# Four-layer token mixer with spatial gating, window pooling and short convolution

A Trainium2 kernel in raw Bass for eight cores, and a series of changes to it. Each change is traced through the code, then its result is given.

The kernel runs twelve passes, one for each of four layers and three token groups, and each pass goes through pool_phase, v_phase, a_phase, c_phase and one output job per tile. PE multiplies the transposed activations hT by weight blocks held in a slot ring that POOL fills by DMA, ACT and DVE evacuate the PSUM banks into scr, vn and mix, and SP issues most of the other loads and stores. Apart from a few explicit waits, every instruction passes through emit, which keeps in a Res the last writer and the readers of each buffer and makes the issuing queue wait on their semaphores. A read waits only for the last writer, a write waits for the writer and all readers, and only PE skips waits on its own semaphore. Banks, scr slots and stats columns are handed out in rotation, and part of the pooling work is queued in later and emitted between other jobs.

## The inputs

The reference program's inputs, by name, type and shape, before any split over the cores:

~~~text
x_prompt: float32 [8, 2048, 1024]
x_sample: float32 [128, 8, 1024]
state_pool: float32 [4, 128, 15, 512]
state_conv: float32 [4, 128, 2, 768]
pre_norm_g: float32 [4, 1024]
w_in: float32 [4, 1024, 6400]
v_norm_g: float32 [4, 768]
w_spatial: float32 [4, 6, 128, 128]
b_spatial: float32 [4, 6, 128]
w_pool_group: float32 [4, 4, 128, 128]
pool_scale: float32 [4, 512]
conv_w: float32 [4, 3, 768]
w_out: float32 [4, 2048, 1024]
post_norm_g: float32 [4, 1024]
~~~

## The kernel

This version passes the check below. Parts that the changes do not touch are left out, as marked.

~~~python
import numpy as np
from contextlib import ExitStack
import concourse.bass as bass
import concourse.mybir as mybir
from concourse.bass_utils import run_bass_kernel_spmd
F32 = mybir.dt.float32
BF16 = mybir.dt.bfloat16
AF = mybir.ActivationFunctionType
ALU = mybir.AluOpType
DEPTH = 4
D = 1024
SEQ = 2048
NCORE = 8
SB = 16
ST = 8
WA, WB, WC = 768, 512, 768
EIN = 6400
EPS = 1e-6
OFF_U, OFF_V, OFF_ZA, OFF_P, OFF_ZB, OFF_XC, OFF_BG, OFF_CG, OFF_ZC = (
    0, 768, 1536, 2304, 2816, 3328, 4096, 4864, 5632)
POOL_W = (2, 4, 8, 16)
GROUPS = [
    ([0, 1, 2, 3, 4, 5], [(0, 3, False), (3, 3, False)]),
    ([6, 7, 8, 9, 10, 11], [(0, 3, False), (3, 3, False)]),
    ([12, 13, 14, 15, 16], [(0, 2, False), (2, 3, True)]),
]
GT = 6
GTOK = GT * 128
NSLOT = 14
NSCR = 10
NX = 4
NHI = 3
NHO = 2
NT = 17
C32_MASKP = 0
C32_MASKS = 1
C32_N = 2
PH = 16
def _host_consts():
# ... lines 40 to 45 left out
    c32[:, C32_MASKS] = ((tp % SB == tt % SB) & (tp // SB <= tt // SB))
    icnt = np.zeros((128, 4, PH), np.float32)
    for gi, w in enumerate(POOL_W):
        icnt[:, gi] = 1.0 / np.minimum(np.arange(PH) + 1, w)
    return (np.ascontiguousarray(cb), np.ascontiguousarray(c32.reshape(128, -1)),
            np.ascontiguousarray(icnt.reshape(128, -1)))
def _w_order():
    out = [(("p", gi), OFF_P + gi * 128, 128) for gi in range(4)]
    out += [("v0", OFF_V, 512), ("v1", OFF_V + 512, 256)]
    for h in range(6):
        out += [(("za", h), OFF_ZA + h * 128, 128), (("u", h), OFF_U + h * 128, 128)]
        if h < 4:
            out.append((("zb", h), OFF_ZB + h * 128, 128))
    for c in range(6):
        for n, o in (("zc", OFF_ZC), ("cg", OFF_CG), ("xc", OFF_XC), ("bg", OFF_BG)):
            out.append(((n, c), o + c * 128, 128))
    return out
W_ORDER = _w_order()
W_READ = []
# ... lines 65 to 70 left out
    def __init__(self):
        self.w = None
        self.r = {}
class Q:
    def __init__(self, h, sem, is_pe=False):
        self.h = h
        self.sem = sem
        self.count = 0
        self.waited = {}
        self.is_pe = is_pe
class DSem:
    def __init__(self, sem, shared=False):
        self.sem = sem
        self.count = 0
        if shared:
            SHARED[id(sem)] = self
SHARED = {}
def toks_of(rs):
    out = []
    for r in rs:
        if r.w is not None:
            out.append(r.w)
        out.extend(r.r.values())
    return out
def emit(q, fn, reads=(), writes=(), dsem=None, extra=()):
    deps = {}
    def add(tok):
        if tok is None:
            return
        s, v = tok
        k = id(s)
        if k in SHARED:
            v = SHARED[k].count
        if k not in deps or deps[k][1] < v:
            deps[k] = (s, v)
    for r in reads:
        add(r.w)
    for w in writes:
        add(w.w)
        for tok in w.r.values():
            add(tok)
    for tok in extra:
        add(tok)
    for k, (s, v) in deps.items():
        if q.is_pe and s is q.sem:
            continue
        if q.waited.get(k, 0) >= v:
            continue
        q.h.wait_ge(s, v)
        q.waited[k] = v
    ins = fn(q.h)
    if dsem is not None:
        dsem.count += 16
        ins.then_inc(dsem.sem, 16)
        tok = (dsem.sem, dsem.count)
    else:
        q.count += 1
        ins.then_inc(q.sem, 1)
        tok = (q.sem, q.count)
    for w in writes:
        w.w = tok
        w.r = {}
    for r in reads:
        k = id(tok[0])
        if k not in r.r or r.r[k][1] < tok[1]:
            r.r[k] = tok
    return tok
def build_nc():
    nc = bass.Bass("TRN2", target_bir_lowering=False)
    def din(name, shape):
        return nc.dram_tensor(name, list(shape), F32, kind="ExternalInput").ap()
    def dout(name, shape):
        return nc.dram_tensor(name, list(shape), F32, kind="ExternalOutput").ap()
# ... lines 144 to 168 left out
    xd = nc.dram_tensor("xd", [NT, 128, D], F32).ap()
    hd = nc.dram_tensor("hd", [NT, 128, D], BF16).ap()
    with ExitStack() as es:
        E = es.enter_context
        def sb(name, shape, dt):
            return E(nc.sbuf_tensor("sb_" + name, list(shape), dt))
        PE = Q(nc.tensor, E(nc.semaphore("s_pe")), is_pe=True)
        ACT = Q(nc.scalar, E(nc.semaphore("s_act")))
        DVE = Q(nc.vector, E(nc.semaphore("s_dve")))
        POOL = Q(nc.gpsimd, E(nc.semaphore("s_pool")))
        SP = Q(nc.sync, E(nc.semaphore("s_sp")))
        all_dsems = []
        def mk_dsem(name, shared=False):
            d = DSem(E(nc.semaphore(name)), shared)
            all_dsems.append(d)
            return d
        ps = E(nc.psum_tensor("ps", [128, 4096], F32))
        bank_res = [Res() for _ in range(8)]
        cstb = sb("cstb", [128, 128], BF16)
        c32 = sb("c32", [128, C32_N, 128], F32)
# ... lines 189 to 195 left out
        histc = sb("histc", [128, 6, 32], F32)
        scarry = sb("scarry", [128, 6, 32], F32)
        ccarry = sb("ccarry", [128, 6, 2], F32)
        pbs = sb("pbs", [128, 4, 23 * SB], F32)
        pbuf = sb("pbuf", [128, 4, PH + GTOK], F32)
        pw = sb("pw", [128, 2, PH + GTOK], F32)
        icnt = sb("icnt", [128, 4, PH], F32)
        stats = sb("stats", [128, 8], F32)
        pre_bc = sb("pre_bc", [128, D], F32)
        post_bc = sb("post_bc", [128, D], F32)
        vg_bc = sb("vg_bc", [128, WA], F32)
        b_bc = sb("b_bc", [128, 2, 768], F32)
        xs = sb("xs", [128, NX, D], F32)
        hin = sb("hin", [128, NHI, D], BF16)
        hout = sb("hout", [128, NHO, D], BF16)
        hT = sb("hT", [128, 8, GTOK], BF16)
        mix = sb("mix", [128, 16, GTOK], BF16)
        vn = sb("vn", [128, GT, WA], BF16)
        wout = sb("wout", [128, 16, D], BF16)
        ring = sb("ring", [128, NSLOT * 1024], BF16)
        scr = sb("scr", [128, NSCR, 512], F32)
        R = {n: Res() for n in (
            "c32", "neghalf", "czero", "wmt", "bdt", "wpg", "pscale", "convw", "histc",
            "scarry", "ccarry", "icnt", "pre_bc", "post_bc", "vg_bc", "b_bc", "cid")}
        R_pbs = [Res() for _ in range(4)]
        R_pbuf = [Res() for _ in range(4)]
        R_pw = [Res(), Res()]
        R_xs = [Res() for _ in range(NX)]
        R_hin = [Res() for _ in range(NHI)]
        R_hout = [Res() for _ in range(NHO)]
        R_xd = [Res() for _ in range(NT)]
        R_hd = [Res() for _ in range(NT)]
        R_hT = [Res() for _ in range(GT)]
        R_mix = [[Res() for _ in range(2)] for _ in range(16)]
        R_vn = [Res() for _ in range(GT)]
        R_scr = [Res() for _ in range(NSCR)]
        R_stat = [Res() for _ in range(8)]
        R_wout = [Res() for _ in range(4)]
        d_setup = mk_dsem("d_setup", True)
        d_setup_sw = mk_dsem("d_setup_sw", True)
        d_cid = mk_dsem("d_cid")
        d_xs = [mk_dsem(f"d_xs{j}") for j in range(NX)]
        d_hT = [mk_dsem(f"d_hT{j}") for j in range(GT)]
        d_hout = [mk_dsem(f"d_hout{j}") for j in range(NHO)]
        d_par = {n: mk_dsem("d_" + n) for n in ("pre", "post", "vg", "b", "pbs", "histc")}
        d_pw = [mk_dsem(f"d_pw{j}") for j in range(2)]
        d_vs = mk_dsem("d_vs")
        d_nsp = mk_dsem("d_nsp", True)
        d_nsc = mk_dsem("d_nsc", True)
        d_wout = [mk_dsem(f"d_wout{i}") for i in range(4)]
        d_ring = [mk_dsem(f"d_r{i}") for i in range(16)]
        st_bank = [0]
        def alloc_banks(n=1):
            p = st_bank[0]
            if n == 2 and p % 2 == 1:
                p += 1
            if p + n > 8:
                p = 0
            st_bank[0] = p + n
            return p
        st_scr = [0]
        def alloc_scr(n=1):
            p = st_scr[0]
            if p + n > NSCR:
                p = 0
            st_scr[0] = p + n
            return p
        st_stat = [0]
        def alloc_stat():
            p = st_stat[0]
            st_stat[0] = (p + 1) % 8
            return p
        def bank(b, n=512):
            return ps[:, 512 * b:512 * b + n]
# ... lines 270 to 273 left out
        class WAlloc:
            pass
        def ring_try_alloc():
            if not pending:
                return False
            item = pending[0]
            n = item["slots"]
            pos = ring_state["pos"]
            if pos + n > NSLOT:
                if any(slot_owner[s] is not None for s in range(pos, NSLOT)):
                    return False
                pos = 0
            if any(slot_owner[s] is not None for s in range(pos, pos + n)):
                return False
            pending.pop(0)
            a = item["alloc"]
            a.slots = list(range(pos, pos + n))
            a.res = [slot_res[s] for s in a.slots]
            for s in a.slots:
                slot_owner[s] = a
            ring_state["pos"] = pos + n
            idx = ring_state["n"]
            ring_state["n"] += 1
            ds = d_ring[idx % 16]
            prev_tok = (ds.sem, ds.count) if ds.count > 0 else None
            ncols = item["ncols"]
            view = ring[:, pos * 1024:pos * 1024 + 8 * ncols].rearrange("p (k e) -> p k e", k=8)
            a.ap = view
            src = w_in[item["l"]][:, 8 * item["r0"]:8 * (item["r0"] + ncols)]
            flat = ring[:, pos * 1024:pos * 1024 + 8 * ncols]
            emit(POOL, lambda g: g.dma_start(out=flat, in_=src), writes=a.res, dsem=ds,
                 extra=[prev_tok] if prev_tok else [])
            return True
        def pump():
            while ring_try_alloc():
                pass
        def release(a):
            for s in a.slots:
                slot_owner[s] = None
            pump()
        def need(a):
            guard = 0
            while not hasattr(a, "slots"):
                assert ring_try_alloc(), "weight ring deadlock (increase NSLOT)"
                guard += 1
                assert guard < 100
            return a
        pass_list = [(g, l) for l in range(DEPTH) for g in range(len(GROUPS))]
        wsched = {}
        for (g, l) in pass_list:
# ... lines 324 to 328 left out
            wsched[(g, l)] = d
        def act(out, in_, func, reads, writes, scale=1.0, accum=None):
            kw = {}
            if accum is not None:
                kw["accum_out"] = accum
            return emit(ACT, lambda a: a.activation(out=out, in_=in_, func=func, scale=scale, **kw),
                        reads=reads, writes=writes)
        def dve_tt(out, in0, in1, op, reads, writes):
            return emit(DVE, lambda v: v.tensor_tensor(out=out, in0=in0, in1=in1, op=op),
                        reads=reads, writes=writes)
        def dve_stt(out, in0, scalar, in1, op0, op1, reads, writes):
            return emit(DVE, lambda v: v.scalar_tensor_tensor(out=out, in0=in0, scalar=scalar, in1=in1,
                                                              op0=op0, op1=op1),
                        reads=reads, writes=writes)
        def dve_copy(out, in_, reads, writes):
            return emit(DVE, lambda v: v.tensor_copy(out, in_), reads=reads, writes=writes)
        def rstd_from(si):
            col = stats[:, si:si + 1]
            emit(POOL, lambda g: g.tensor_scalar(out=col, in0=col, scalar1=EPS, scalar2=None, op0=ALU.add),
                 reads=[R_stat[si]], writes=[R_stat[si]])
            emit(POOL, lambda g: g.tensor_tensor(out=col, in0=col, in1=neghalf[:], op=ALU.pow),
                 reads=[R_stat[si], R["neghalf"]], writes=[R_stat[si]])
            return col
        st_rot = {"xs": 0, "hin": 0, "hout": 0}
        def rot(name, n):
            p = st_rot[name]
            st_rot[name] = (p + 1) % n
            return p
        def setup_loads():
            emit(SP, lambda s_: s_.dma_start(out=c32[:].rearrange("p a b -> p (a b)"), in_=cst32_d),
                 writes=[R["c32"]], dsem=d_setup)
            emit(SP, lambda s_: s_.dma_start(out=pscale[:], in_=pscale_d), writes=[R["pscale"]], dsem=d_setup)
            emit(SP, lambda s_: s_.dma_start(out=convw[:], in_=convw_d), writes=[R["convw"]], dsem=d_setup)
            emit(SP, lambda s_: s_.dma_start(out=icnt[:].rearrange("p a b -> p (a b)"), in_=icnt_d),
                 writes=[R["icnt"]], dsem=d_setup)
        def setup_pool():
            emit(POOL, lambda g_: g_.dma_start(out=cstb[:], in_=cstb_d), writes=[R["cid"]], dsem=d_cid)
            emit(POOL, lambda g_: g_.memset(neghalf[:], -0.5), writes=[R["neghalf"]])
            emit(POOL, lambda g_: g_.memset(czero[:], 0.0), writes=[R["czero"]])
            for gi in range(4):
                emit(DVE, lambda v_, gi=gi: v_.memset(pbuf[:, gi, 0:PH], 0.0), writes=[R_pbuf[gi]])
        def warm_up():
            act(stats[:, 0:1], czero[:, 0:1], AF.Square, reads=[R["czero"]], writes=[R_stat[0]])
            emit(DVE, lambda v_: v_.memset(mix[:, 0, 0:512], 0.0), writes=R_mix[0])
            def fill(pe):
                for _ in range(24):
                    ins = pe.matmul(bank(7), lhsT=mix[:, 0, 0:128], rhs=mix[:, 0, 0:512], start=True, stop=True)
                return ins
            emit(PE, fill, reads=R_mix[0], writes=[bank_res[7]])
        def setup_wpg():
            emit(POOL, lambda g_: g_.dma_start(out=wpg[:], in_=w_pg.rearrange("l g d e -> d (l g) e")),
                 writes=[R["wpg"]], dsem=d_setup_sw)
        def stage_spatial(src, i):
            emit(SP, lambda q: q.dma_start(out=pw[:, i, 0:768], in_=src), writes=[R_pw[i]], dsem=d_pw[i])
        def mask_spatial(dst, dname, i, mask):
            dve_tt(dst[:], pw[:, i, 0:768].rearrange("p (a b) -> p a b", a=6),
                   c32[:, mask, :].unsqueeze(1).to_broadcast([128, 6, 128]), ALU.mult,
                   reads=[R_pw[i], R["c32"]], writes=[R[dname]])
        def load_sample_layer(l):
            emit(SP, lambda q: q.dma_start(out=pbs[:, :, 0:15 * SB],
                                           in_=sp_in[l].rearrange("p (g t) -> p g t", g=4)),
                 writes=R_pbs, dsem=d_par["pbs"])
            emit(SP, lambda q: q.dma_start(out=histc[:].rearrange("p c k -> p (c k)"), in_=sc_in[l]),
                 writes=[R["histc"]], dsem=d_par["histc"])
        def load_pre(l, q=SP):
            emit(q, lambda q: q.dma_start(out=pre_bc[:], in_=pre_g[l]), writes=[R["pre_bc"]], dsem=d_par["pre"])
        def load_post(l):
            emit(SP, lambda q: q.dma_start(out=post_bc[:], in_=post_g[l]), writes=[R["post_bc"]], dsem=d_par["post"])
        def load_vg(l):
            emit(SP, lambda q: q.dma_start(out=vg_bc[:], in_=v_g[l]), writes=[R["vg_bc"]], dsem=d_par["vg"])
        def load_b(l):
            emit(SP, lambda q: q.dma_start(out=b_bc[:].rearrange("p a b -> p (a b)"), in_=b_sp[l]),
                 writes=[R["b_bc"]], dsem=d_par["b"])
        def wout_piece(l, k):
            src = w_out[l].rearrange("p (k d) -> p k d", k=16)
            q4 = k // 4
            ex = toks_of([R_wout[q4]]) if k % 4 == 0 else []
            emit(POOL, lambda q: q.dma_start(out=wout[:, k, :], in_=src[:, k, :]), dsem=d_wout[q4], extra=ex)
            if k % 4 == 3:
                R_wout[q4].w = (d_wout[q4].sem, d_wout[q4].count)
                R_wout[q4].r = {}
        def load_x(l, t, q=SP):
            s = rot("xs", NX)
            if l == 0:
                src = x_s if t == 16 else x_p[t * 128:(t + 1) * 128, :]
                rd = []
            else:
                src = xd[t]
                rd = [R_xd[t]]
            emit(q, lambda q_: q_.dma_start(out=xs[:, s, :], in_=src), reads=rd, writes=[R_xs[s]], dsem=d_xs[s])
            return s
        def load_hT(j, t):
            emit(SP, lambda q: q.dma_start_transpose(out=hT[:, :, j * 128:(j + 1) * 128], in_=hd[t]),
                 reads=[R_hd[t]], writes=[R_hT[j]], dsem=d_hT[j])
        def norm_rows(s, dst, R_dst):
            si = alloc_stat()
            ju = alloc_scr()
            act(scr[:, ju, :].bitcast(BF16), xs[:, s, :], AF.Square, reads=[R_xs[s]],
                writes=[R_scr[ju], R_stat[si]], scale=float(D) ** -0.5, accum=stats[:, si:si + 1])
            rs = rstd_from(si)
            dve_stt(dst, xs[:, s, :], rs, pre_bc[:], ALU.mult, ALU.mult,
                    reads=[R_xs[s], R_stat[si], R["pre_bc"]], writes=[R_dst])
        def norm_to_hd(s, t):
            o = rot("hout", NHO)
            norm_rows(s, hout[:, o, :], R_hout[o])
            emit(SP, lambda q: q.dma_start(out=hd[t], in_=hout[:, o, :]), reads=[R_hout[o]], writes=[R_hd[t]],
                 dsem=d_hout[o])
        def t_job(j, s):
            b = alloc_banks()
            pb = bank(b).bitcast(BF16)
            def tr(pe):
                for k in range(8):
                    ins = pe.transpose(out=pb[:, k * 128:(k + 1) * 128], in_=hin[:, s, k * 128:(k + 1) * 128],
                                       identity=cstb[:])
                return ins
            emit(PE, tr, reads=[R_hin[s], R["cid"]], writes=[bank_res[b]])
            act(hT[:, :, j * 128:(j + 1) * 128], pb.rearrange("p (k t) -> p k t", k=8), AF.Copy,
                reads=[bank_res[b]], writes=[R_hT[j]])
        def v_job(g, l, j):
            tiles, sts = GROUPS[g]
            nt = len(tiles)
            t = tiles[j]
            W = wsched[(g, l)]
            is_s = (t == 16)
            b = alloc_banks(2)
            def vjob(pe):
                for (c0, n, bo) in ((0, 512, 0), (512, 256, 1)):
                    for k in range(8):
                        ins = pe.matmul(ps[:, 512 * (b + bo):512 * (b + bo) + n],
                                        lhsT=hT[:, k, j * 128:(j + 1) * 128],
                                        rhs=W[f"v{bo}"].ap[:, k, 0:n], start=(k == 0), stop=(k == 7))
                return ins
            emit(PE, vjob, reads=[R_hT[j]] + W["v0"].res + W["v1"].res, writes=[bank_res[b], bank_res[b + 1]])
            vps = ps[:, 512 * b:512 * b + WA]
            si = alloc_stat()
            ju = alloc_scr()
            act(scr[:, ju, :].bitcast(BF16)[:, 0:WA], vps, AF.Square, reads=[bank_res[b], bank_res[b + 1]],
                writes=[R_scr[ju], R_stat[si]], scale=float(WA) ** -0.5, accum=stats[:, si:si + 1])
            rs = rstd_from(si)
            if is_s:
                sv = alloc_scr(2)
                R_sv = [R_scr[sv], R_scr[sv + 1]]
                stg = scr[:, sv:sv + 2, :].rearrange("p a b -> p (a b)")[:, 0:WA]
                dve_stt(stg, vps, rs, vg_bc[:], ALU.mult, ALU.mult,
                        reads=[bank_res[b], bank_res[b + 1], R_stat[si], R["vg_bc"]], writes=R_sv)
                emit(SP, lambda q: q.dma_start(out=vs_o[l], in_=stg), reads=R_sv, dsem=d_vs)
                dve_copy(vn[:, j, :], stg, reads=R_sv, writes=[R_vn[j]])
            else:
                dve_stt(vn[:, j, :], vps, rs, vg_bc[:], ALU.mult, ALU.mult,
                        reads=[bank_res[b], bank_res[b + 1], R_stat[si], R["vg_bc"]], writes=[R_vn[j]])
        def in_job(b, wa, sts_i):
            j0, n, _ = sts_i
            N = n * 128
            def f(pe):
                for k in range(8):
                    ins = pe.matmul(bank(b, N), lhsT=wa.ap[:, k, :], rhs=hT[:, k, j0 * 128:j0 * 128 + N],
                                    start=(k == 0), stop=(k == 7))
                return ins
            emit(PE, f, reads=[R_hT[j0 + jj] for jj in range(n)] + wa.res, writes=[bank_res[b]])
        def np_of(sts_i):
            j0, n, is_s = sts_i
            return (n - 1 if is_s else n) * 128
        def p_job(g, l, gi, si_):
            sti = GROUPS[g][1][si_]
            j0, n, is_s = sti
            b = alloc_banks()
            in_job(b, need(wsched[(g, l)][("p", gi)]), sti)
            Np = np_of(sti)
            act(pbuf[:, gi, PH + j0 * 128:PH + j0 * 128 + Np], bank(b, Np), AF.Copy,
                reads=[bank_res[b]], writes=[R_pbuf[gi]])
            if is_s:
                act(pbs[:, gi, 15 * SB:23 * SB], ps[:, 512 * b + Np:512 * b + Np + 128], AF.Copy,
                    reads=[bank_res[b]], writes=[R_pbs[gi]])
        later = []
        def later_pop(n):
            for _ in range(min(n, len(later))):
                later.pop(0)()
        def window_ops(src, n0, n, step, w, R_src):
            cur, R_cur, off, k = src, R_src, 0, 1
            buf = 0
            while k < w:
                ext = (w - 2 * k) * step
                a = n0 - ext
                ln = n + ext
                o, i0, i1 = (pw[:, buf, 0:ln], cur[:, a - off:a - off + ln],
                             cur[:, a - off - k * step:a - off - k * step + ln])
                later.append(lambda o=o, i0=i0, i1=i1, r_=R_cur, w_=R_pw[buf]:
                             dve_tt(o, i0, i1, ALU.add, reads=[r_], writes=[w_]))
                cur, R_cur, off = pw[:, buf, :], R_pw[buf], a
                buf ^= 1
                k *= 2
            return cur[:, n0 - off:n0 - off + n], R_cur
        def pool_vec(g, l, gi):
            tiles, sts = GROUPS[g]
            w = POOL_W[gi]
            Np = sum(np_of(x) for x in sts)
            dv = mix[:, 6 + gi, :]
            R_d = R_mix[6 + gi]
            src = pbuf[:, gi, :]
            sv, R_s = window_ops(src, PH, Np, 1, w, R_pbuf[gi])
            def tail():
                dve_stt(dv[:, 0:Np], sv, 1.0 / w, src[:, PH:PH + Np], ALU.mult, ALU.subtract,
                        reads=[R_s, R_pbuf[gi]], writes=R_d)
                if tiles[0] == 0:
                    dve_tt(sv[:, 0:PH], sv[:, 0:PH], icnt[:, gi, :], ALU.mult, reads=[R_s, R["icnt"]], writes=[R_s])
                    dve_tt(dv[:, 0:PH], sv[:, 0:PH], src[:, PH:2 * PH], ALU.subtract,
                           reads=[R_s, R_pbuf[gi]], writes=R_d)
                if g < len(GROUPS) - 1:
                    dve_copy(src[:, 0:PH], src[:, Np:Np + PH], reads=[R_pbuf[gi]], writes=[R_pbuf[gi]])
                else:
                    emit(DVE, lambda v_: v_.memset(src[:, 0:PH], 0.0), writes=[R_pbuf[gi]])
            later.append(tail)
            if sts[-1][2]:
                srs = pbs[:, gi, :]
                sv2, R_s2 = window_ops(srs, 15 * SB, 128, SB, w, R_pbs[gi])
                later.append(lambda: dve_stt(dv[:, Np:Np + 128], sv2, 1.0 / w, srs[:, 15 * SB:23 * SB],
                                             ALU.mult, ALU.subtract, reads=[R_s2, R_pbs[gi]], writes=R_d))
        def zb_job(g, l, gi, si_):
            sti = GROUPS[g][1][si_]
            N = sti[1] * 128
            b = alloc_banks()
            in_job(b, need(wsched[(g, l)][("zb", gi)]), sti)
            gz = alloc_scr()
            act(scr[:, gz, 0:N], bank(b, N), AF.Silu, reads=[bank_res[b]], writes=[R_scr[gz]])
            return gz
        def wpg_job(g, l, gi, si_, gz):
            j0, n, _ = GROUPS[g][1][si_]
            N = n * 128
            b = alloc_banks()
            dv = mix[:, 6 + gi, j0 * 128:j0 * 128 + N]
            emit(PE, lambda pe: pe.matmul(bank(b, N), lhsT=wpg[:, l * 4 + gi, :], rhs=dv, start=True, stop=True),
                 reads=[R_mix[6 + gi][si_], R["wpg"]], writes=[bank_res[b]])
            dve_stt(dv, bank(b, N), pscale[:, l * 4 + gi:l * 4 + gi + 1], scr[:, gz, 0:N], ALU.mult, ALU.mult,
                    reads=[bank_res[b], R_scr[gz], R["pscale"]], writes=[R_mix[6 + gi][si_]])
        def pool_state_out(l):
            emit(SP, lambda q: q.dma_start(
                out=nsp_p[l].rearrange("p (a b) -> p a b", a=4), in_=pbuf[:, :, 512:512 + PH]),
                 reads=R_pbuf, dsem=d_nsp)
            emit(SP, lambda q: q.dma_start(out=nsp_s[l].rearrange("p (g t) -> p g t", g=4),
                                           in_=pbs[:, :, 8 * SB:23 * SB]),
                 reads=R_pbs, dsem=d_nsp)
# ... lines 570 to 574 left out
            def ojob(pe):
                for half in range(2):
                    for k in range(16):
                        ins = pe.matmul(bank(b + half), lhsT=mix[:, k, j * 128:(j + 1) * 128],
                                        rhs=wout[:, k, half * 512:(half + 1) * 512],
                                        start=(k == 0), stop=(k == 15))
                return ins
# ... lines 582 to 604 left out
        def conv_state_out(l):
            emit(SP, lambda q: q.dma_start(out=nsc_p[l], in_=ccarry[:].rearrange("p a b -> p (a b)")),
                 reads=[R["ccarry"]], dsem=d_nsc)
            emit(SP, lambda q: q.dma_start(out=nsc_s[l], in_=scarry[:].rearrange("p a b -> p (a b)")),
                 reads=[R["scarry"]], dsem=d_nsc)
        def pool_phase(g, l, order, hook):
            nst = len(GROUPS[g][1])
            done = [0] * 4
            for i, (gi, si_) in enumerate(order):
                p_job(g, l, gi, si_)
                done[gi] += 1
                if done[gi] == nst:
                    release(wsched[(g, l)][("p", gi)])
                    pool_vec(g, l, gi)
                hook(i)
        def v_phase(g, l, hook):
            W = wsched[(g, l)]
            need(W["v0"])
            need(W["v1"])
            for j in range(len(GROUPS[g][0])):
                v_job(g, l, j)
                hook(j)
            release(W["v0"])
            release(W["v1"])
        def a_phase(g, l, hook):
            W = wsched[(g, l)]
            sts = GROUPS[g][1]
            for h in range(6):
                wza = need(W[("za", h)])
                wu = need(W[("u", h)])
                t1s = []
                for si_, sti in enumerate(sts):
                    j0, n, is_s = sti
                    N = n * 128
                    b = alloc_banks()
                    in_job(b, wza, sti)
                    ga = alloc_scr()
                    act(scr[:, ga, 0:N], bank(b, N), AF.Silu, reads=[bank_res[b]], writes=[R_scr[ga]])
                    b = alloc_banks()
                    in_job(b, wu, sti)
                    t1 = alloc_scr()
                    t1s.append(t1)
                    dve_tt(scr[:, t1, 0:N], bank(b, N), scr[:, ga, 0:N], ALU.mult,
                           reads=[bank_res[b], R_scr[ga]], writes=[R_scr[t1]])
                release(wza)
                release(wu)
                for si_, (j0, n, is_s) in enumerate(sts):
                    N = n * 128
                    npr = n - 1 if is_s else n
                    b = alloc_banks()
                    def sjob(pe, b=b, j0=j0, n=n, npr=npr):
                        for jj in range(n):
                            o = ps[:, 512 * b + jj * 128:512 * b + (jj + 1) * 128]
                            rhs = wmt[:, h, :] if jj < npr else bdt[:, h, :]
                            ins = pe.matmul(o, lhsT=vn[:, j0 + jj, h * 128:(h + 1) * 128], rhs=rhs,
                                            start=True, stop=True)
                        return ins
                    emit(PE, sjob, reads=[R_vn[j0 + jj] for jj in range(n)] + [R["wmt"], R["bdt"]],
                         writes=[bank_res[b]])
                    t1 = t1s[si_]
                    sm = alloc_scr()
                    for (c0, m, k) in ((0, npr, 0), (npr, n - npr, 1)):
                        if m == 0:
                            continue
                        bv = b_bc[:, k, h * 128:(h + 1) * 128]
                        o_ = scr[:, sm, c0 * 128:(c0 + m) * 128]
                        i_ = ps[:, 512 * b + c0 * 128:512 * b + (c0 + m) * 128]
                        if m > 1:
                            bv = bv.unsqueeze(1).to_broadcast([128, m, 128])
                            o_ = o_.rearrange("p (n t) -> p n t", n=m)
                            i_ = i_.rearrange("p (n t) -> p n t", n=m)
                        dve_tt(o_, i_, bv, ALU.add, reads=[bank_res[b], R["b_bc"]], writes=[R_scr[sm]])
                    dve_tt(mix[:, h, j0 * 128:j0 * 128 + N], scr[:, sm, 0:N], scr[:, t1, 0:N], ALU.mult,
                           reads=[R_scr[sm], R_scr[t1]], writes=[R_mix[h][si_]])
                later_pop(4 if g == 2 else 2)
                if h < 4:
                    if h == 3:
                        later_pop(len(later))
                    gzs = [zb_job(g, l, h, si_) for si_ in range(len(sts))]
                    release(W[("zb", h)])
                    for si_ in range(len(sts)):
                        wpg_job(g, l, h, si_, gzs[si_])
                hook(h)
        def c_phase(g, l, hook):
            W = wsched[(g, l)]
            sts = GROUPS[g][1]
            for c in range(6):
# ... lines 692 to 697 left out
                for si_, sti in enumerate(sts):
                    j0, n, is_s = sti
                    N = n * 128
                    b = alloc_banks()
                    in_job(b, wzc, sti)
                    gc = alloc_scr()
                    act(scr[:, gc, 0:N], bank(b, N), AF.Silu, reads=[bank_res[b]], writes=[R_scr[gc]])
                    b = alloc_banks()
                    in_job(b, wcg, sti)
                    cgs = alloc_scr()
                    act(scr[:, cgs, 0:N], bank(b, N), AF.Copy, reads=[bank_res[b]], writes=[R_scr[cgs]])
                    b = alloc_banks()
# ... lines 710 to 739 left out
                    for (taps, yv) in segs:
                        emit(ACT, lambda a_, yv=yv, taps=taps: a_.activation(out=yv, in_=taps[0], func=AF.Copy, scale=cw[:, 0:1]),
                             reads=[R_cx, R["convw"]], writes=[R_scr[y]])
                        dve_stt(yv, taps[1], cw[:, 1:2], yv, ALU.mult, ALU.add,
                                reads=[R_cx, R["convw"], R_scr[y]], writes=[R_scr[y]])
                        dve_stt(yv, taps[2], cw[:, 2:3], yv, ALU.mult, ALU.add,
                                reads=[R_cx, R["convw"], R_scr[y]], writes=[R_scr[y]])
                    for f_ in late_c:
                        f_()
                    b = alloc_banks()
                    in_job(b, wbg, sti)
                    dve_tt(scr[:, gc, 0:N], bank(b, N), scr[:, gc, 0:N], ALU.mult,
                           reads=[bank_res[b], R_scr[gc]], writes=[R_scr[gc]])
                    dve_tt(mix[:, 10 + c, j0 * 128:j0 * 128 + N], scr[:, y, 0:N], scr[:, gc, 0:N], ALU.mult,
                           reads=[R_scr[y], R_scr[gc]], writes=[R_mix[10 + c][si_]])
                release(wcg)
                release(wxc)
                release(wzc)
                release(wbg)
                hook(c)
        def run_pass(pi):
            g, l = pass_list[pi]
            tiles, sts = GROUPS[g]
            nt = len(tiles)
            last = pi == len(pass_list) - 1
            nxt = None if last else pass_list[pi + 1]
            ntiles = [] if last else GROUPS[nxt[0]][0]
            gmaj = [(gi, si_) for gi in range(4) for si_ in range(2)]
            xq = []
            if pi == 0:
                load_pre(0, ACT)
                sl = [load_x(0, 0), load_x(0, 1)]
                sl += [load_x(0, 2, ACT), load_x(0, 3)]
                def after_x(k):
                    POOL.h.wait_ge(d_xs[k].sem, 16)
                    POOL.waited[id(d_xs[k].sem)] = 16
                warm_up()
                after_x(0)
                ring_try_alloc()
                norm_rows(sl[0], hin[:, 0, :], R_hin[0])
                after_x(1)
                ring_try_alloc()
                norm_rows(sl[1], hin[:, 1, :], R_hin[1])
                sl.append(load_x(0, 4))
                t_job(0, 0)
                after_x(2)
                ring_try_alloc()
                ring_try_alloc()
                norm_rows(sl[2], hin[:, 2, :], R_hin[2])
                sl.append(load_x(0, 5))
                t_job(1, 1)
                after_x(3)
                pump()
                setup_loads()
                load_vg(0)
                t_job(2, 2)
                def hook(i):
                    if i < 3:
                        norm_rows(sl[3 + i], hin[:, i, :], R_hin[i])
                    if i >= 1 and i < 4:
                        t_job(2 + i, i - 1)
                    later_pop(2 if i > 4 else 0)
                pool_phase(g, l, [(gi, si_) for si_ in range(2) for gi in range(4)], hook)
                setup_wpg()
                w32 = mix[:, 10:12, :].rearrange("p k t -> p (k t)").bitcast(F32)
                R_w32 = R_mix[10] + R_mix[11]
                emit(SP, lambda q: q.dma_start(out=w32, in_=w_sp[0]), writes=R_w32, dsem=d_pw[1])
                load_b(0)
            else:
                def hook(i):
                    if i == 2:
                        while carry_over:
                            carry_over.pop(0)()
                    elif i > 2:
                        later_pop(2 if g == 2 else 1)
                pool_phase(g, l, gmaj, hook)
            wo = list(range(16)) if g == 0 else []
            init_t = list(GROUPS[pi + 1][0]) if pi < 2 else []
            init_s = []
            def init_load():
                if init_t:
                    t = init_t.pop(0)
                    init_s.append((load_x(0, t), t))
            if pi == 1:
                load_pre(0)
            def hook(j):
                if wo:
                    wout_piece(l, wo.pop(0))
                if j >= 3 or nt - j <= 3:
                    init_load()
                later_pop(2 if g == 2 else 1)
                if pi == 0 and j == 4:
                    dve_tt(wmt[:], w32.rearrange("p (a b) -> p a b", a=6),
                           c32[:, C32_MASKP, :].unsqueeze(1).to_broadcast([128, 6, 128]), ALU.mult,
                           reads=R_w32 + [R["c32"]], writes=[R["wmt"]])
            v_phase(g, l, hook)
            if g == 0:
                load_post(l)
            def hook(h):
                if g == 2 and h == 3:
                    pool_state_out(l)
                if wo:
                    wout_piece(l, wo.pop(0))
                if init_s:
                    norm_to_hd(*init_s.pop(0))
                    init_load()
            a_phase(g, l, hook)
            def hook(c):
                if wo:
                    wout_piece(l, wo.pop(0))
                if c == 1 and (g == 0 or pi == 1) and l + 1 < DEPTH:
                    load_pre(l + 1)
                if c == 0 and g == 2 and l + 1 < DEPTH:
                    load_vg(l + 1)
                    load_b(l + 1)
                if c == 0 and g == 1:
                    load_sample_layer(l)
                if c == 4:
                    for k in range(3):
                        xq.append(load_x(l, tiles[k]))
            c_phase(g, l, hook)
            if g == 2:
                conv_state_out(l)
            stage = None
            if g == 1:
                stage_spatial(w_sm[l], 0)
                stage = lambda: mask_spatial(bdt, "bdt", 0, C32_MASKS)
            elif g == 2 and l + 1 < DEPTH:
                stage_spatial(w_sp[l + 1], 1)
                stage = lambda: mask_spatial(wmt, "wmt", 1, C32_MASKP)
            for k, t in enumerate(ntiles):
# ... lines 871 to 873 left out
            for j in range(nt):
                post = out_job(g, l, j, xq[j])
                while pend_norm:
                    pend_norm.pop(0)()
                post()
                if norm_l:
# ... lines 880 to 889 left out
        for dsm in all_dsems:
            if dsm.count:
                nc.sync.wait_ge(dsm.sem, dsm.count)
    return nc
_CACHE = {}
# ... lines 895 to 955 left out
~~~

## The check

Each version is built for the chip and then run in the instruction-level simulator with its race detector on. The run must end, and the outputs must be finite and agree with the reference within bounds. A version can fail by a data race (a PSUM bank conflict among them), a semaphore race, a deadlock, NaN or inf, wrong values, a read of memory that it has not written, or a refusal by the build. The simulator fills memory that was never written with NaN and refuses most reads of bytes that still belong to an earlier tile.

## Change 1, to the kernel above

~~~diff
--- before.py
+++ after.py
@@ -26,7 +26,7 @@
 ]
 GT = 6
 GTOK = GT * 128
-NSLOT = 14
+NSLOT = 17
 NSCR = 10
 NX = 4
 NHI = 3
@@ -206,10 +206,10 @@
         vg_bc = sb("vg_bc", [128, WA], F32)
         b_bc = sb("b_bc", [128, 2, 768], F32)
         xs = sb("xs", [128, NX, D], F32)
-        hin = sb("hin", [128, NHI, D], BF16)
         hout = sb("hout", [128, NHO, D], BF16)
         hT = sb("hT", [128, 8, GTOK], BF16)
         mix = sb("mix", [128, 16, GTOK], BF16)
+        hin = mix[:, 12:16, :].rearrange("p k t -> p (k t)").rearrange("p (s d) -> p s d", s=NHI)
         vn = sb("vn", [128, GT, WA], BF16)
         wout = sb("wout", [128, 16, D], BF16)
         ring = sb("ring", [128, NSLOT * 1024], BF16)
@@ -370,8 +370,10 @@
         def warm_up():
             act(stats[:, 0:1], czero[:, 0:1], AF.Square, reads=[R["czero"]], writes=[R_stat[0]])
             emit(DVE, lambda v_: v_.memset(mix[:, 0, 0:512], 0.0), writes=R_mix[0])
+            fill_pe(24)
+        def fill_pe(k):
             def fill(pe):
-                for _ in range(24):
+                for _ in range(k):
                     ins = pe.matmul(bank(7), lhsT=mix[:, 0, 0:128], rhs=mix[:, 0, 0:512], start=True, stop=True)
                 return ins
             emit(PE, fill, reads=R_mix[0], writes=[bank_res[7]])
@@ -469,13 +471,12 @@
                 sv = alloc_scr(2)
                 R_sv = [R_scr[sv], R_scr[sv + 1]]
                 stg = scr[:, sv:sv + 2, :].rearrange("p a b -> p (a b)")[:, 0:WA]
+            dve_stt(vn[:, j, :], vps, rs, vg_bc[:], ALU.mult, ALU.mult,
+                    reads=[bank_res[b], bank_res[b + 1], R_stat[si], R["vg_bc"]], writes=[R_vn[j]])
+            if is_s:
                 dve_stt(stg, vps, rs, vg_bc[:], ALU.mult, ALU.mult,
                         reads=[bank_res[b], bank_res[b + 1], R_stat[si], R["vg_bc"]], writes=R_sv)
                 emit(SP, lambda q: q.dma_start(out=vs_o[l], in_=stg), reads=R_sv, dsem=d_vs)
-                dve_copy(vn[:, j, :], stg, reads=R_sv, writes=[R_vn[j]])
-            else:
-                dve_stt(vn[:, j, :], vps, rs, vg_bc[:], ALU.mult, ALU.mult,
-                        reads=[bank_res[b], bank_res[b + 1], R_stat[si], R["vg_bc"]], writes=[R_vn[j]])
         def in_job(b, wa, sts_i):
             j0, n, _ = sts_i
             N = n * 128
@@ -767,39 +768,55 @@
             gmaj = [(gi, si_) for gi in range(4) for si_ in range(2)]
             xq = []
             if pi == 0:
-                load_pre(0, ACT)
-                sl = [load_x(0, 0), load_x(0, 1)]
-                sl += [load_x(0, 2, ACT), load_x(0, 3)]
+                sl = [load_x(0, 0)]
+                load_pre(0)
+                sl += [load_x(0, 1), load_x(0, 2), load_x(0, 3)]
                 def after_x(k):
-                    POOL.h.wait_ge(d_xs[k].sem, 16)
-                    POOL.waited[id(d_xs[k].sem)] = 16
+                    n = 16 * (1 + k // NX)
+                    POOL.h.wait_ge(d_xs[k % NX].sem, n)
+                    POOL.waited[id(d_xs[k % NX].sem)] = n
+                def nr(k):
+                    norm_rows(sl[k], hin[:, k % NHI, :], R_hin[k % NHI])
+                def tj(k, n):
+                    t_job(k, k % NHI)
+                    if n:
+                        fill_pe(n)
+                def pj(gi, si_):
+                    p_job(g, l, gi, si_)
                 warm_up()
-                after_x(0)
-                ring_try_alloc()
-                norm_rows(sl[0], hin[:, 0, :], R_hin[0])
-                after_x(1)
-                ring_try_alloc()
-                norm_rows(sl[1], hin[:, 1, :], R_hin[1])
+                nr(0)
+                nr(1)
                 sl.append(load_x(0, 4))
-                t_job(0, 0)
+                tj(0, 8)
                 after_x(2)
                 ring_try_alloc()
+                nr(2)
+                sl.append(load_x(0, 5))
+                tj(1, 5)
+                after_x(3)
                 ring_try_alloc()
-                norm_rows(sl[2], hin[:, 2, :], R_hin[2])
-                sl.append(load_x(0, 5))
-                t_job(1, 1)
-                after_x(3)
-                pump()
+                nr(3)
+                tj(2, 4)
                 setup_loads()
                 load_vg(0)
-                t_job(2, 2)
-                def hook(i):
-                    if i < 3:
-                        norm_rows(sl[3 + i], hin[:, i, :], R_hin[i])
-                    if i >= 1 and i < 4:
-                        t_job(2 + i, i - 1)
-                    later_pop(2 if i > 4 else 0)
-                pool_phase(g, l, [(gi, si_) for si_ in range(2) for gi in range(4)], hook)
+                pj(0, 0)
+                after_x(4)
+                ring_try_alloc()
+                ring_try_alloc()
+                nr(4)
+                pj(1, 0)
+                tj(3, 0)
+                pump()
+                nr(5)
+                pj(2, 0)
+                tj(4, 0)
+                pj(3, 0)
+                tj(5, 0)
+                for gi in range(4):
+                    pj(gi, 1)
+                    release(wsched[(g, l)][("p", gi)])
+                    pool_vec(g, l, gi)
+                    later_pop(2 if gi else 0)
                 setup_wpg()
                 w32 = mix[:, 10:12, :].rearrange("p k t -> p (k t)").bitcast(F32)
                 R_w32 = R_mix[10] + R_mix[11]
@@ -823,7 +840,7 @@
             if pi == 1:
                 load_pre(0)
             def hook(j):
-                if wo:
+                if wo and pi > 0:
                     wout_piece(l, wo.pop(0))
                 if j >= 3 or nt - j <= 3:
                     init_load()
@@ -838,15 +855,16 @@
             def hook(h):
                 if g == 2 and h == 3:
                     pool_state_out(l)
-                if wo:
+                if wo and (pi > 0 or h >= 2):
                     wout_piece(l, wo.pop(0))
                 if init_s:
                     norm_to_hd(*init_s.pop(0))
                     init_load()
             a_phase(g, l, hook)
             def hook(c):
-                if wo:
-                    wout_piece(l, wo.pop(0))
+                for _ in range(3 if pi == 0 else 1):
+                    if wo:
+                        wout_piece(l, wo.pop(0))
                 if c == 1 and (g == 0 or pi == 1) and l + 1 < DEPTH:
                     load_pre(l + 1)
                 if c == 0 and g == 2 and l + 1 < DEPTH:
~~~

The change places hin inside mix, raises NSLOT to 17, unrolls the first pass's start, writes vn straight from PSUM and reschedules that pass's wout_piece calls. Two things are to be checked: whether every t_job read of hin ends before mix[:, 12:16, :] is written under its separate R_mix entries, and whether all sixteen wout_piece calls of the first pass precede its out_job.

`hin` now covers `mix[:, 12:16, :]`, 4 × 768 = 3 × 1024 columns, and `R_hin` shares no entry with `R_mix`. Its readers are the PE transposes that `tj` emits under `if pi == 0:`, the last in `tj(5, 0)`. The DVE multiply of `c_phase` into `mix[:, 10 + c, ...]` reaches row 12 at c = 2. It reads `scr[:, gc, 0:N]`, filled by a DVE op that waited on `s_pe` for `in_job(b, wbg, sti)`, whose count lies above every `t_job` count. The Trainium skill (TensorE: Matmul & The Clock Gate) states that MATMULs, which include transposes, complete in program order. All reads of `hin` have therefore ended before row 12 is overwritten.

`wo` starts with 16 entries. In pass 0 the `v_phase` hook issues none, the `a_phase` hook issues one at each of h = 2 to 5, and the `c_phase` hook issues three at each of c = 0 to 3. That is 4 + 12 = 16. Later passes with `g == 0` issue 6 + 6 + 4 = 16. `c_phase` returns before the loop that calls `out_job`, so wout is complete in emission order and each `R_wout[q4].w` is set.

Verdict: it passes the check.

Result: the version passed the check.

## Change 2, on top of change 1

~~~diff
--- before.py
+++ after.py
@@ -855,16 +855,15 @@
             def hook(h):
                 if g == 2 and h == 3:
                     pool_state_out(l)
-                if wo and (pi > 0 or h >= 2):
+                if wo:
                     wout_piece(l, wo.pop(0))
                 if init_s:
                     norm_to_hd(*init_s.pop(0))
                     init_load()
             a_phase(g, l, hook)
             def hook(c):
-                for _ in range(3 if pi == 0 else 1):
-                    if wo:
-                        wout_piece(l, wo.pop(0))
+                if wo:
+                    wout_piece(l, wo.pop(0))
                 if c == 1 and (g == 0 or pi == 1) and l + 1 < DEPTH:
                     load_pre(l + 1)
                 if c == 0 and g == 2 and l + 1 < DEPTH:
~~~

The change drops the first-pass condition on wout_piece in the a_phase hook and issues at most one piece per c_phase hook in every pass. Two things are to be checked: whether the hooks of the first pass issue all sixteen pieces of wout before ojob reads them, and whether R_wout[q4].w holds the final d_wout[q4] count for each group when out_job is emitted.

`wo` is `list(range(16))` when `g == 0`, and each `wo.pop(0)` feeds one `wout_piece`. In the version it starts from, the `v_phase` hook tests `if wo and pi > 0:`, which the diff leaves alone, so pass 0 issues no piece there. The `a_phase` hook runs for h = 0 to 5 and issues k = 0 to 5. The `c_phase` hook runs for c = 0 to 5 and now issues one piece each, k = 6 to 11. The hooks of pass 0 issue 12 pieces, and 12, 13, 14 and 15 are still in `wo` when `out_job` is called.

`R_wout[q4].w` is set only where `k % 4 == 3`. The pieces k = 3, 7 and 11 set groups 0 to 2, each to a `d_wout` count of 64. Group 3 gets no piece, so `R_wout[3].w` stays `None`, and `add` returns at once on `None`: the entry orders nothing. `ojob` runs `for k in range(16):` in each half. At k = 12 of the first half it takes `wout[:, 12, 0:512]`, which no DMA has written in this first pass, so PE reads memory that was never written.

Verdict: it reads memory that it has not written, or goes out of bounds.

Result: the version read memory that it had not written, or went out of bounds.

~~~text
RuntimeError: Attempt to read data for sbuf tensor sb_wout (id: 32) accessed memory that's uninitialized
~~~

## Change 3, on top of change 1

~~~diff
--- before.py
+++ after.py
@@ -204,6 +204,7 @@
         pre_bc = sb("pre_bc", [128, D], F32)
         post_bc = sb("post_bc", [128, D], F32)
         vg_bc = sb("vg_bc", [128, WA], F32)
+        vstage = sb("vstage", [128, WA], F32)
         b_bc = sb("b_bc", [128, 2, 768], F32)
         xs = sb("xs", [128, NX, D], F32)
         hout = sb("hout", [128, NHO, D], BF16)
@@ -216,7 +217,7 @@
         scr = sb("scr", [128, NSCR, 512], F32)
         R = {n: Res() for n in (
             "c32", "neghalf", "czero", "wmt", "bdt", "wpg", "pscale", "convw", "histc",
-            "scarry", "ccarry", "icnt", "pre_bc", "post_bc", "vg_bc", "b_bc", "cid")}
+            "scarry", "ccarry", "icnt", "vstage", "pre_bc", "post_bc", "vg_bc", "b_bc", "cid")}
         R_pbs = [Res() for _ in range(4)]
         R_pbuf = [Res() for _ in range(4)]
         R_pw = [Res(), Res()]
@@ -233,6 +234,7 @@
         R_wout = [Res() for _ in range(4)]
         d_setup = mk_dsem("d_setup", True)
         d_setup_sw = mk_dsem("d_setup_sw", True)
+        d_icnt = mk_dsem("d_icnt")
         d_cid = mk_dsem("d_cid")
         d_xs = [mk_dsem(f"d_xs{j}") for j in range(NX)]
         d_hT = [mk_dsem(f"d_hT{j}") for j in range(GT)]
@@ -359,8 +361,6 @@
                  writes=[R["c32"]], dsem=d_setup)
             emit(SP, lambda s_: s_.dma_start(out=pscale[:], in_=pscale_d), writes=[R["pscale"]], dsem=d_setup)
             emit(SP, lambda s_: s_.dma_start(out=convw[:], in_=convw_d), writes=[R["convw"]], dsem=d_setup)
-            emit(SP, lambda s_: s_.dma_start(out=icnt[:].rearrange("p a b -> p (a b)"), in_=icnt_d),
-                 writes=[R["icnt"]], dsem=d_setup)
         def setup_pool():
             emit(POOL, lambda g_: g_.dma_start(out=cstb[:], in_=cstb_d), writes=[R["cid"]], dsem=d_cid)
             emit(POOL, lambda g_: g_.memset(neghalf[:], -0.5), writes=[R["neghalf"]])
@@ -468,9 +468,8 @@
                 writes=[R_scr[ju], R_stat[si]], scale=float(WA) ** -0.5, accum=stats[:, si:si + 1])
             rs = rstd_from(si)
             if is_s:
-                sv = alloc_scr(2)
-                R_sv = [R_scr[sv], R_scr[sv + 1]]
-                stg = scr[:, sv:sv + 2, :].rearrange("p a b -> p (a b)")[:, 0:WA]
+                stg = vstage[:]
+                R_sv = [R["vstage"]]
             dve_stt(vn[:, j, :], vps, rs, vg_bc[:], ALU.mult, ALU.mult,
                     reads=[bank_res[b], bank_res[b + 1], R_stat[si], R["vg_bc"]], writes=[R_vn[j]])
             if is_s:
@@ -677,7 +676,7 @@
                         dve_tt(o_, i_, bv, ALU.add, reads=[bank_res[b], R["b_bc"]], writes=[R_scr[sm]])
                     dve_tt(mix[:, h, j0 * 128:j0 * 128 + N], scr[:, sm, 0:N], scr[:, t1, 0:N], ALU.mult,
                            reads=[R_scr[sm], R_scr[t1]], writes=[R_mix[h][si_]])
-                later_pop(4 if g == 2 else 2)
+                later_pop(2 if h == 0 else 3)
                 if h < 4:
                     if h == 3:
                         later_pop(len(later))
@@ -768,6 +767,9 @@
             gmaj = [(gi, si_) for gi in range(4) for si_ in range(2)]
             xq = []
             if pi == 0:
+                W0 = wsched[(g, l)]
+                emit(SP, lambda s_: s_.dma_start(out=icnt[:].rearrange("p a b -> p (a b)"), in_=icnt_d),
+                     writes=[R["icnt"]], dsem=d_icnt)
                 sl = [load_x(0, 0)]
                 load_pre(0)
                 sl += [load_x(0, 1), load_x(0, 2), load_x(0, 3)]
@@ -783,30 +785,25 @@
                         fill_pe(n)
                 def pj(gi, si_):
                     p_job(g, l, gi, si_)
+                for _ in range(4):
+                    ring_try_alloc()
                 warm_up()
                 nr(0)
                 nr(1)
                 sl.append(load_x(0, 4))
                 tj(0, 8)
-                after_x(2)
-                ring_try_alloc()
                 nr(2)
                 sl.append(load_x(0, 5))
                 tj(1, 5)
-                after_x(3)
-                ring_try_alloc()
                 nr(3)
                 tj(2, 4)
-                setup_loads()
                 load_vg(0)
                 pj(0, 0)
+                nr(4)
                 after_x(4)
-                ring_try_alloc()
-                ring_try_alloc()
-                nr(4)
+                pump()
                 pj(1, 0)
                 tj(3, 0)
-                pump()
                 nr(5)
                 pj(2, 0)
                 tj(4, 0)
@@ -817,7 +814,11 @@
                     release(wsched[(g, l)][("p", gi)])
                     pool_vec(g, l, gi)
                     later_pop(2 if gi else 0)
+                v1 = W0["v1"].res[0].w
+                SP.h.wait_ge(*v1)
+                SP.waited[id(v1[0])] = v1[1]
                 setup_wpg()
+                setup_loads()
                 w32 = mix[:, 10:12, :].rearrange("p k t -> p (k t)").bitcast(F32)
                 R_w32 = R_mix[10] + R_mix[11]
                 emit(SP, lambda q: q.dma_start(out=w32, in_=w_sp[0]), writes=R_w32, dsem=d_pw[1])
@@ -840,7 +841,7 @@
             if pi == 1:
                 load_pre(0)
             def hook(j):
-                if wo and pi > 0:
+                if wo and (pi > 0 or j >= 2):
                     wout_piece(l, wo.pop(0))
                 if j >= 3 or nt - j <= 3:
                     init_load()
@@ -855,14 +856,14 @@
             def hook(h):
                 if g == 2 and h == 3:
                     pool_state_out(l)
-                if wo and (pi > 0 or h >= 2):
+                if wo:
                     wout_piece(l, wo.pop(0))
                 if init_s:
                     norm_to_hd(*init_s.pop(0))
                     init_load()
             a_phase(g, l, hook)
             def hook(c):
-                for _ in range(3 if pi == 0 else 1):
+                for _ in range(2 if pi == 0 else 1):
                     if wo:
                         wout_piece(l, wo.pop(0))
                 if c == 1 and (g == 0 or pi == 1) and l + 1 < DEPTH:
~~~

The change adds vstage and d_icnt, moves setup_loads behind an SP wait on the v1 weights, allocates ring slots earlier, and changes the later_pop and wout_piece schedules. Two things are to be checked: whether W0["v1"] has a DMA token that POOL reaches without waiting on later SP work, and whether each later entry writing mix[:, 6 + gi, :] is emitted before wpg_job reads that row.

`W_ORDER` puts "v0" and "v1" directly after the four p blocks. A block takes `8 * ncols` elements and a slot holds 1024, so these need 4 + 4 + 2 = 10 of 17 slots. Four `ring_try_alloc()` calls place the p blocks, and the `pump()` behind `after_x(4)` places v0 and v1, which gives `W0["v1"].res[0].w` the token of its POOL DMA. Ahead of that DMA, POOL waits for the Squares of `nr(0)` to `nr(4)` and for `d_xs[0]` at 32. The x and `pre_g` loads behind these stand on SP before `SP.h.wait_ge(*v1)`. SP waits for nothing that waits for later SP work.

`pool_vec` queues log2(w) window steps and a tail: 2, 3, 4 and 5 entries, cumulatively 2, 5, 9 and 14. With the sample tile the sums are 4, 10, 18 and 28. Before `a_phase`, pass 0 pops 6 + 6 = 12, later passes with g below 2 pop 5 + 6 = 11, and g = 2 pops 10 + 10 = 20. Rows 6 to 8 need 9 or 18, so they are complete before h = 0. For row 9, `later_pop(len(later))` at h = 3 precedes `wpg_job`.

Verdict: it passes the check.

Result: the version passed the check.

## Change 4, on top of change 3

~~~diff
--- before.py
+++ after.py
@@ -473,9 +473,13 @@
             dve_stt(vn[:, j, :], vps, rs, vg_bc[:], ALU.mult, ALU.mult,
                     reads=[bank_res[b], bank_res[b + 1], R_stat[si], R["vg_bc"]], writes=[R_vn[j]])
             if is_s:
-                dve_stt(stg, vps, rs, vg_bc[:], ALU.mult, ALU.mult,
-                        reads=[bank_res[b], bank_res[b + 1], R_stat[si], R["vg_bc"]], writes=R_sv)
-                emit(SP, lambda q: q.dma_start(out=vs_o[l], in_=stg), reads=R_sv, dsem=d_vs)
+                def f32_out():
+                    emit(ACT, lambda a: a.activation(out=stg, in_=vps, func=AF.Copy, scale=rs),
+                         reads=[bank_res[b], bank_res[b + 1], R_stat[si], R_vn[j]], writes=R_sv)
+                    emit(POOL, lambda q: q.tensor_tensor(out=stg, in0=stg, in1=vg_bc[:], op=ALU.mult),
+                         reads=R_sv + [R["vg_bc"]], writes=R_sv)
+                    emit(SP, lambda q: q.dma_start(out=vs_o[l], in_=stg), reads=R_sv, dsem=d_vs)
+                v_tail.append(f32_out)
         def in_job(b, wa, sts_i):
             j0, n, _ = sts_i
             N = n * 128
@@ -500,6 +504,7 @@
                 act(pbs[:, gi, 15 * SB:23 * SB], ps[:, 512 * b + Np:512 * b + Np + 128], AF.Copy,
                     reads=[bank_res[b]], writes=[R_pbs[gi]])
         later = []
+        v_tail = []
         def later_pop(n):
             for _ in range(min(n, len(later))):
                 later.pop(0)()
@@ -646,6 +651,8 @@
                     t1s.append(t1)
                     dve_tt(scr[:, t1, 0:N], bank(b, N), scr[:, ga, 0:N], ALU.mult,
                            reads=[bank_res[b], R_scr[ga]], writes=[R_scr[t1]])
+                while v_tail:
+                    v_tail.pop(0)()
                 release(wza)
                 release(wu)
                 for si_, (j0, n, is_s) in enumerate(sts):
~~~

The change defers the sample tile's float32 output to a_phase through v_tail, computing it with an ACT copy from PSUM scaled by rs and a POOL multiply by vg_bc. Two things are to be checked: whether the banks behind vps and the stats column rs still hold that tile's values when f32_out is emitted, and whether the ACT and DVE reads of vps are ordered.

Tile 16 is the last of its group, so its `v_job` ends `v_phase`. `alloc_banks(2)` gave it an even b and left the pointer at b + 2. Until `v_tail` is drained at h = 0, `a_phase` takes four single banks, two for each of two `sts` entries: b + 2 to b + 5 modulo 8, never b or b + 1. None of `norm_rows`, `v_job` and `out_job` runs in between, and nothing that does run there calls `alloc_stat`, so column `si` keeps its value. When `f32_out` is emitted, ACT becomes a recorded reader of both banks, and the next PE writer of either waits for it. The banks and `rs` still belong to tile 16.

Square writes `R_stat[si]`; POOL's two steps wait for it, and the `dve_stt` into `vn` waits for POOL. The ACT copy lists `R_vn[j]` in its reads, and that entry's writer is exactly this `dve_stt`, so ACT waits on `s_dve` for its count. The Trainium skill (PSUM — Partial Sum Buffer) says that an increment attached to an engine instruction fires on completion. The three reads of `vps` thus run one after another, ACT, DVE, ACT.

Verdict: it passes the check.

Result: the version passed the check.

## Change 5, on top of change 3

~~~diff
--- before.py
+++ after.py
@@ -204,7 +204,6 @@
         pre_bc = sb("pre_bc", [128, D], F32)
         post_bc = sb("post_bc", [128, D], F32)
         vg_bc = sb("vg_bc", [128, WA], F32)
-        vstage = sb("vstage", [128, WA], F32)
         b_bc = sb("b_bc", [128, 2, 768], F32)
         xs = sb("xs", [128, NX, D], F32)
         hout = sb("hout", [128, NHO, D], BF16)
@@ -217,7 +216,7 @@
         scr = sb("scr", [128, NSCR, 512], F32)
         R = {n: Res() for n in (
             "c32", "neghalf", "czero", "wmt", "bdt", "wpg", "pscale", "convw", "histc",
-            "scarry", "ccarry", "icnt", "vstage", "pre_bc", "post_bc", "vg_bc", "b_bc", "cid")}
+            "scarry", "ccarry", "icnt", "pre_bc", "post_bc", "vg_bc", "b_bc", "cid")}
         R_pbs = [Res() for _ in range(4)]
         R_pbuf = [Res() for _ in range(4)]
         R_pw = [Res(), Res()]
@@ -468,14 +467,16 @@
                 writes=[R_scr[ju], R_stat[si]], scale=float(WA) ** -0.5, accum=stats[:, si:si + 1])
             rs = rstd_from(si)
             if is_s:
-                stg = vstage[:]
-                R_sv = [R["vstage"]]
-            dve_stt(vn[:, j, :], vps, rs, vg_bc[:], ALU.mult, ALU.mult,
-                    reads=[bank_res[b], bank_res[b + 1], R_stat[si], R["vg_bc"]], writes=[R_vn[j]])
-            if is_s:
+                sv = alloc_scr(2)
+                R_sv = [R_scr[sv], R_scr[sv + 1]]
+                stg = scr[:, sv:sv + 2, :].rearrange("p a b -> p (a b)")[:, 0:WA]
                 dve_stt(stg, vps, rs, vg_bc[:], ALU.mult, ALU.mult,
                         reads=[bank_res[b], bank_res[b + 1], R_stat[si], R["vg_bc"]], writes=R_sv)
                 emit(SP, lambda q: q.dma_start(out=vs_o[l], in_=stg), reads=R_sv, dsem=d_vs)
+                dve_copy(vn[:, j, :], stg, reads=R_sv, writes=[R_vn[j]])
+            else:
+                dve_stt(vn[:, j, :], vps, rs, vg_bc[:], ALU.mult, ALU.mult,
+                        reads=[bank_res[b], bank_res[b + 1], R_stat[si], R["vg_bc"]], writes=[R_vn[j]])
         def in_job(b, wa, sts_i):
             j0, n, _ = sts_i
             N = n * 128
~~~

The change removes vstage, stages the sample tile's float32 result in two scr slots, and fills that tile's vn by dve_copy from the staging area. Two things are to be checked: whether later users of the two scr slots wait for both dve_copy and the vs_o transfer, and whether vn[:, j, :] is written for sample and other tiles alike before sjob reads it.

`alloc_scr(2)` gives slots `sv` and `sv + 1`, and `R_sv` holds both entries. `dve_stt` becomes their writer. The SP transfer then adds a reader under `d_vs` and `dve_copy` one under `s_dve`; `r.r` is keyed by semaphore, so both stay. Tile 16 ends `v_phase`, and at h = 0 `a_phase` takes two `ga`, two `t1`, two `sm` and two `gz`, which are the other eight of `NSCR = 10` slots. The ninth allocation, `ga` at h = 1, is slot `sv`. Its Silu names `R_scr[ga]` in `writes`, and `emit` adds the writer and every token in `w.r`. ACT therefore waits for the transfer and for the copy before overwriting the slot.

For t = 16, `dve_copy(vn[:, j, :], stg, ...)` lists `R_sv` in its reads, and since only PE skips its own semaphore, DVE waits on `s_dve` for the staged result. Any other tile takes the `else` branch, a `dve_stt` into `vn[:, j, :]`. Both name `R_vn[j]` in `writes`. All five tiles of that group pass through `v_phase` before `a_phase`, and `sjob` lists `R_vn[j0 + jj]`, so PE waits for each row.

Verdict: it passes the check.

Result: the version passed the check.

## Change 6, on top of change 3

~~~diff
--- before.py
+++ after.py
@@ -204,7 +204,6 @@
         pre_bc = sb("pre_bc", [128, D], F32)
         post_bc = sb("post_bc", [128, D], F32)
         vg_bc = sb("vg_bc", [128, WA], F32)
-        vstage = sb("vstage", [128, WA], F32)
         b_bc = sb("b_bc", [128, 2, 768], F32)
         xs = sb("xs", [128, NX, D], F32)
         hout = sb("hout", [128, NHO, D], BF16)
@@ -217,7 +216,7 @@
         scr = sb("scr", [128, NSCR, 512], F32)
         R = {n: Res() for n in (
             "c32", "neghalf", "czero", "wmt", "bdt", "wpg", "pscale", "convw", "histc",
-            "scarry", "ccarry", "icnt", "vstage", "pre_bc", "post_bc", "vg_bc", "b_bc", "cid")}
+            "scarry", "ccarry", "icnt", "pre_bc", "post_bc", "vg_bc", "b_bc", "cid")}
         R_pbs = [Res() for _ in range(4)]
         R_pbuf = [Res() for _ in range(4)]
         R_pw = [Res(), Res()]
@@ -468,13 +467,16 @@
                 writes=[R_scr[ju], R_stat[si]], scale=float(WA) ** -0.5, accum=stats[:, si:si + 1])
             rs = rstd_from(si)
             if is_s:
-                stg = vstage[:]
-                R_sv = [R["vstage"]]
+                sv = alloc_scr(2)
+                R_sv = [R_scr[sv], R_scr[sv + 1]]
+                stg = scr[:, sv:sv + 2, :].rearrange("p a b -> p (a b)")[:, 0:WA]
             dve_stt(vn[:, j, :], vps, rs, vg_bc[:], ALU.mult, ALU.mult,
                     reads=[bank_res[b], bank_res[b + 1], R_stat[si], R["vg_bc"]], writes=[R_vn[j]])
             if is_s:
-                dve_stt(stg, vps, rs, vg_bc[:], ALU.mult, ALU.mult,
-                        reads=[bank_res[b], bank_res[b + 1], R_stat[si], R["vg_bc"]], writes=R_sv)
+                emit(ACT, lambda a: a.activation(out=stg, in_=vps, func=AF.Copy, scale=rs),
+                     reads=[bank_res[b], bank_res[b + 1], R_stat[si]], writes=R_sv)
+                emit(POOL, lambda q: q.tensor_tensor(out=stg, in0=stg, in1=vg_bc[:], op=ALU.mult),
+                     reads=R_sv + [R["vg_bc"]], writes=R_sv)
                 emit(SP, lambda q: q.dma_start(out=vs_o[l], in_=stg), reads=R_sv, dsem=d_vs)
         def in_job(b, wa, sts_i):
             j0, n, _ = sts_i
~~~

The change replaces vstage with two scr slots and computes the sample tile's float32 output by an ACT copy of vps scaled by rs, then a POOL multiply by vg_bc. Two things are to be checked: whether the DVE read of vps for vn and the ACT read never access the same PSUM bank at once, and whether later users of those scr slots wait for the vs_o transfer.

Two instructions now read `vps` after `rstd_from`: the `dve_stt` into `vn[:, j, :]` and the `AF.Copy` into `stg`. Both list `bank_res[b]`, `bank_res[b + 1]` and `R_stat[si]` as reads, and for a read `emit` adds only `r.w`, here the PE count of `vjob` and the POOL count of the pow. Their writes are disjoint: `R_vn[j]` on DVE, `R_sv` on ACT. Tokens already in `R_sv` come from earlier users of those slots, so any `s_dve` count among them lies below that of this `dve_stt`. Nothing makes either engine wait for the other. Once the pow completes, both may stream the same 768 columns of the same two banks over all 128 partitions.

The slots themselves are guarded: the POOL multiply and the vs_o transfer name `R_sv`, and a later writer waits for the `d_vs` token. The fault is in the banks. The Trainium skill (PSUM — Partial Sum Buffer) says that ACT and DVE reading one bank and quadrant together collide, reads against reads included, and the hardware does not arbitrate. The two reads of `vps` form a race.

Verdict: it fails with a data race.

Result: the version failed with a data race.

~~~text
PsumBankConflict: PSUM bank conflict (core 0): DVE READ(ps) and the earlier Activation READ(ps) both use PSUM bank 6, partitions 0-31, and nothing orders them: the earlier instruction is Activation instruction #254 and engine DVE is only synchronized with Activation instructions through #253. Two engines may not access one 2048-byte PSUM bank within the same 32-partition quadrant at the same time, reads included and whether or not their bytes overlap (here partitions 0-127 on Activation and 0-127 on DVE): the bank is one single-ported RAM per partition and the hardware does not arbitrate. On trn2 the NEFF runs to completion and NRT reports TRAINIUM_NC_ERROR_TYPE_PSUM_COLLISION (NRT_EXEC_COMPLETED_WITH_ERR, code 1004), a colliding read can return corrupted data and a colliding Activation or DVE write is mostly dropped; measured for every pairing of a PE write, an Activation read or write and a DVE read or write in one block, clean across quadrants and across banks. Order the two with a semaphore wait, or put them on different banks. (neuron-cc's scheduler fences such pairs, in a pass concourse does not run; Tile serializes the accesses to each PSUM bank.)
[cut]
~~~
